# A change to a kernel

A Trainium2 kernel in raw Bass. Each change is traced through the code before it is run; then its result is given, and at the end why.

## The inputs

From the reference program:

~~~python
D_MODEL = 1024
BATCH = 1
SEQ = 256
DEPTH = 2
N_MIXERS = 2
N_META = 16
Q_BLOCK = 128
SB_HEADS = 16
SB_HEAD_DIM = D_MODEL // SB_HEADS
DIFF_HEAD_DIM = 64
DIFF_HEADS = D_MODEL // (2 * DIFF_HEAD_DIM)
ROPE_THETA = 10000.0
D_FF = 2816
N_EXPERTS = 8
TOP_K = 2
D_FF_EXPERT = 3584
NORM_EPS = 1e-6
N_SB = (DEPTH + 1) // 2
N_DIFF = DEPTH // 2
N_DENSE = (DEPTH + 1) // 2
N_MOE = DEPTH // 2
kernel_name = "hybrid_stickbreaking_diffattn_moe"
_drawn_inputs = setup_inputs
def setup_inputs(seed: int = 0) -> dict:
    key = jax.random.key(seed)
    ks = jax.random.split(key, 20)
    f32 = jnp.float32
    def w(k, shape, fan_in):
        return jax.random.normal(k, shape, f32) * (fan_in ** -0.5)
    return {
        "x": jax.random.normal(ks[0], (BATCH, SEQ, D_MODEL), f32),
        "meta_tokens": jax.random.normal(ks[1], (N_META, D_MODEL), f32),
        "norm_gains": 1.0 + 0.05 * jax.random.normal(ks[2], (DEPTH, 2, D_MODEL), f32),
        "sb_w_qkv": w(ks[3], (N_SB, D_MODEL, 3 * D_MODEL), D_MODEL),
        "sb_w_o": w(ks[4], (N_SB, D_MODEL, D_MODEL), D_MODEL),
        "diff_w_qkv": w(ks[5], (N_DIFF, D_MODEL, 3 * D_MODEL), D_MODEL),
        "diff_w_o": w(ks[6], (N_DIFF, D_MODEL, D_MODEL), D_MODEL),
        "diff_subln": 1.0 + 0.05 * jax.random.normal(ks[7], (N_DIFF, 2 * DIFF_HEAD_DIM), f32),
        "diff_lambda_q1": 0.1 * jax.random.normal(ks[8], (N_DIFF, DIFF_HEAD_DIM), f32),
        "diff_lambda_k1": 0.1 * jax.random.normal(ks[9], (N_DIFF, DIFF_HEAD_DIM), f32),
        "diff_lambda_q2": 0.1 * jax.random.normal(ks[10], (N_DIFF, DIFF_HEAD_DIM), f32),
        "diff_lambda_k2": 0.1 * jax.random.normal(ks[11], (N_DIFF, DIFF_HEAD_DIM), f32),
        "ffn_w_gate": w(ks[12], (N_DENSE, D_MODEL, D_FF), D_MODEL),
        "ffn_w_up": w(ks[13], (N_DENSE, D_MODEL, D_FF), D_MODEL),
        "ffn_w_down": w(ks[14], (N_DENSE, D_FF, D_MODEL), D_FF),
        "moe_router": w(ks[15], (N_MOE, D_MODEL, N_EXPERTS), D_MODEL),
        "moe_w_gate": w(ks[16], (N_MOE, N_EXPERTS, D_MODEL, D_FF_EXPERT), D_MODEL),
        "moe_w_up": w(ks[17], (N_MOE, N_EXPERTS, D_MODEL, D_FF_EXPERT), D_MODEL),
        "moe_w_down": w(ks[18], (N_MOE, N_EXPERTS, D_FF_EXPERT, D_MODEL), D_FF_EXPERT),
        "final_norm": 1.0 + 0.05 * jax.random.normal(ks[19], (D_MODEL,), f32),
    }
def setup_inputs(seed=0):
    import zlib
    import numpy as np
    out = dict(_drawn_inputs(seed))
    spreads = {}
    factors = {'diff_lambda_k1': 8.0, 'diff_lambda_q2': 8.0}
    for name, (base, spread) in spreads.items():
        noise = np.random.default_rng([zlib.crc32(name.encode()), seed]).standard_normal(out[name].shape)
        drawn = base * np.exp(spread * noise) if base else spread * noise
        out[name] = __import__('jax').numpy.asarray(drawn.astype(out[name].dtype))
    for name, factor in factors.items():
        out[name] = (out[name] * factor).astype(out[name].dtype)
    return out
~~~

## The kernel

This version passes the check below. Parts that the changes do not touch are left out, as marked.

~~~python
import math
from contextlib import ExitStack
import numpy as np
import concourse.bass as bass
from concourse import mybir
F32 = mybir.dt.float32
F32R = mybir.dt.float32r
BF16 = mybir.dt.bfloat16
I32 = mybir.dt.int32
ALU = mybir.AluOpType
ACT = mybir.ActivationFunctionType
AX_X = mybir.AxisListType.X
P = 128
D = 1024
KD = D // P
META = 16
SEQ = 256
L = META + SEQ
HD = 64
# ... lines 20 to 23 left out
E = 8
# ... lines 25 to 29 left out
CHUNK = 4096
WIDE = CHUNK // KD
HALF = WIDE // P * P
QT = SEQ // P
BANK = 512
# ... lines 35 to 49 left out
N_UP = -(-FF // WIDE)
# ... lines 51 to 55 left out
FC = FE // WIDE
# ... lines 57 to 60 left out
RAW_SLOTS, SPLIT_SLOTS = 11, 3
LENT = 2 * SPLIT_SLOTS
def places(rounds):
    return [(s, n) for n, r in enumerate(rounds) for s in r]
ROUND = range(RAW_SLOTS)
# ... lines 66 to 75 stand in the diff
SUMS = (4, 7, 5, 6)
O_BANKS = (0, 1, 2, 3, VT_BANK, SCORES[1], SCORES[1] + 1, PV_BANK)
BACKS = (0, 1, 4, 3, 5, 6, 2, 0)
D_SCORES, DV_BANK, TURN_BANK, WT_BANK, DO_BANK = 2, 4, 5, 6, 7
D_O_BANKS = (0, 0, 1, 1, DV_BANK, DV_BANK, D_SCORES, D_SCORES)
# ... lines 81 to 85 left out
PLACES = SEQ + 2 * E
# ... lines 87 to 99 left out
def constants():
# ... lines 101 to 104 left out
    before = (r[:, None] < r[None, :]).astype(np.float32)
# ... lines 106 to 112 left out
    slots = np.broadcast_to(np.arange(1, P + 1, dtype=np.float32), (P, P))
    numbers = np.broadcast_to(np.arange(E, dtype=np.float32), (P, E))
    earlier = np.arange(E)[None, :] < np.arange(E)[:, None]
# ... lines 116 to 122 left out
def build(nc, tokens, vectors, sb_qkv, sb_o, d_qkv, d_o, ffn_gate, ffn_up, ffn_down, router, moe_gate, moe_up, moe_down, final_norm,
          c_base, c_stick, c_diff, c_route, out):
    ctx = ExitStack()
    with ctx:
# ... lines 127 to 130 left out
        ps = ctx.enter_context(nc.psum_tensor("ps", [P, 8, BANK], F32))
# ... lines 132 to 176 left out
        def layer1(own):
# ... lines 178 to 180 left out
            for name in ("cos_q", "by_cos_q", "swap_q", "sq", "o"):
                b[name] = sb("head_" + name, [P, SEQ], where=own)
            for name in ("by_cos_k", "swap_k"):
                b[name] = sb("head_" + name, [P, L], where=own)
            b["sin_q"] = sb("head_sin_q", [P, SEQ], where=own)
            for name in ("vT", "v"):
                b[name] = sb("head_" + name, [P, 2, 3 * P], where=own)
            b["wT"] = sb("wT", [P, 3 * P + SEQ], where=own)
            return b
        def experts(own):
            b = {}
            for name, shape in (("tok", [P, QT, D]), ("sil", [P, BANK]), ("act", [P, BANK]), ("y", [P, D]),
                                ("pick", [P, QT, P]), ("pick_few", [P, QT, P])):
                b[name] = sb(name, shape, where=own)
            for name, width in (("payT", 3 * SEQ), ("gh", KD * P), ("gl", KD * P), ("eah", 2 * BANK), ("eal", 2 * BANK)):
# ... lines 196 to 202 stand in the diff
        sb("before_parts", [P, 16])
        xh, xl = phase(parts)
        sq3, raw_more = phase(lambda own: (sb("sq3", [P, 4 * BANK], where=own), sb("raw_more", [P, PIECE], where=own)))
        sb("overlay", [P, 2 * (KD * L + P - META)])
        b0, bf, b1, bm = phase(layer0), phase(feed_forward), phase(layer1), phase(experts)
# ... lines 208 to 255 left out
        y_ev, sc_done, acc_done = sem("y_ev"), sem("sc_done"), sem("acc_done")
# ... lines 257 to 259 left out
        wide_high, wide_low, few_y = sem("wide_high"), sem("wide_low"), sem("few_y")
        pick_of, pick_turned, pick_kept = sem("pick_of"), sem("pick_turned"), sem("pick_kept")
        few_gathered = sem("few_gathered")
        few_ready, few_used, few_sil, few_prod = sem("few_ready"), sem("few_used"), sem("few_sil"), sem("few_prod")
        few_turned, few_act_ready = sem("few_turned"), sem("few_act_ready")
# ... lines 265 to 280 left out
        at = {c: j for j, c in enumerate(unit_chunks)}
        def few_up_at(i):
            return CPU // FC * 2 * i - 2 if i else 0
        def few_down_at(i):
            return min(CPU // FC * 2 * i + 8, PIECES - 2)
        few_pieces = [None] * PIECES
        for i in range(FC):
            for half in range(2):
# ... lines 289 to 294 stand in the diff
            if s == 6:
                return raw_more[:]
            if 9 <= s < RAW_SLOTS:
                return flat[:, 0:PIECE] if s == 9 else sq3[:]
            part_, slot = (s - 7, SPLIT_SLOTS) if s < RAW_SLOTS else ((s - RAW_SLOTS) % 2, (s - RAW_SLOTS) // 2)
# ... lines 300 to 302 left out
        def few_piece(p):
            return raw_place(FEW_PLACES[p][0])
        def last_at(taken, s):
            return max([p for p, at_ in enumerate(taken) if at_[0] == s], default=None)
        def half_of(parts_, i):
            return parts_[:, i % 2 * BANK:(i % 2 + 1) * BANK]
# ... lines 309 to 315 left out
        def wide_in(a, few, p, first=False):
# ... lines 317 to 326 left out
        def raw_f(w):
            return w.bitcast(F32)
# ... lines 329 to 337 left out
        def _(sp):
# ... lines 339 to 357 left out
            def load_piece(e, to, s, kind, i, half):
                source = weights_of[kind][bass.ds(e * (FC * 2 * P) + P * (2 * i + half), P), :]
                sp.dma_start(to, source).then_inc(piece_landed[s], 16)
            def load_wide(a, e, few=None, first=False):
                taken = FIRST_PLACES if first else WIDE_PLACES
                for p, (s, n) in enumerate(taken):
# ... lines 364 to 377 left out
                    else:
                        sp.wait_ge(few_used, few * PIECES + last_at(FEW_PLACES, s) + 1)
# ... lines 380 to 404 left out
            def store(t, half):
                s = slice(half * BANK, (half + 1) * BANK)
                sp.dma_start(out[0, t * P:(t + 1) * P, s], bm["tok"][:, t, s]).then_inc(stores, 16)
# ... lines 408 to 417 left out
        def _(pool):
# ... lines 419 to 430 left out
            pool.dma_start(xn[:, 0:D], final_norm[None, :].to_broadcast([P, D])).then_inc(gain_in, 16)
        @block.scalar
        def _(act):
            def split_high(c):
# ... lines 435 to 439 left out
                act.copy(wh[:, c % 2, 0:n], raw[:, c % 3, 0:n]).then_inc(wh_ready, 1)
            def split_high_half(c, half):
# ... lines 442 to 446 left out
                act.copy(wh[:, c % 2, s], raw[:, c % 3, s]).then_inc(wh_ready if half else wh_half, 1)
# ... lines 448 to 462 left out
            def split_high_part(i):
                act.wait_ge(part_landed[i], 16)
                act.copy(part(wh, i), part(raw, i)).then_inc(part_high if i < 2 else wh_ready, 1)
# ... lines 466 to 481 left out
            act.copy(b0["stick"][:], soft_row[:, 0:2 * P]).then_inc(stick_ready, 1)
            act.copy(b0["mask"][:, 0:P + DIAG], soft_row[:, 2 * P:3 * P + DIAG]).then_inc(stick_ready, 1)
# ... lines 484 to 502 left out
            def pair_keep_high(p):
# ... lines 504 to 506 left out
                act.copy(b0["keep_h"][:], b0["soft"][:]).then_inc(kh_ready, 1)
            def pair_out_high(p):
                act.wait_ge(pv_done, p + 1)
                act.copy(b0["oh"][:, p * L:(p + 1) * L], ps[:, PV_BANK, 0:L]).then_inc(oh_ready, 1)
# ... lines 511 to 531 left out
            for i in range(N_UP):
                for f in range(4 * i, 4 * i + up_tiles(i)):
                    act.wait_ge(g_free, f + 1)
                    act.activation(xn3[:, f % 8, :], xn3[:, f % 8, :], ACT.Silu).then_inc(sil_ready, 1)
                split_high(C_UP + 2 * i + 2)
                for f in range(4 * i, 4 * i + up_tiles(i)):
                    act.wait_ge(prod_ready, f + 1)
                    act.copy(bf["ah"][:, f, :], xn3[:, f % 8, :]).then_inc(ah_ready, 1)
# ... lines 540 to 554 left out
            def head_out_high(n):
                act.wait_ge(sub_ready, n + 1)
                act.copy(b1["oh"][:, n * SEQ:(n + 1) * SEQ], b1["o"][:]).then_inc(oh_ready, 1)
            def head_weights(n):
# ... lines 559 to 562 left out
                act.copy(wT[:, 0:4 * P], ps[:, WT_BANK, :]).then_inc(wt_ev, 1)
                act.copy(wT[:, 4 * P:], ps[:, TURN_BANK, 3 * P:]).then_inc(wt_ev, 1)
# ... lines 565 to 578 left out
            def head_out(n):
# ... lines 580 to 582 left out
                act.copy(b1["o"][:], ps[:, DO_BANK, 0:SEQ]).then_inc(do_ev, 1)
                act.activation(b1["sq"][:], ps[:, DO_BANK, 0:SEQ], ACT.Square).then_inc(do_ev, 1)
            def head_values(n):
# ... lines 586 to 588 left out
                act.copy(b1["v"][:, n % 2, :], ps[:, TURN_BANK, 0:3 * P]).then_inc(v_ev, 1)
# ... lines 590 to 622 left out
            def unit_split(few, a, p, first=False):
                act.wait_ge(*wide_in(a, few, p, first))
                act.wait_ge(wh_used, split_free(a, p, first and p == 0))
                act.wait_ge(wl_ready, split_free(a, p, first and p == 0))
                act.copy(split_piece(wh, p), raw_piece(p, first)).then_inc(wh_ready, 1)
# ... lines 628 to 636 left out
            act.copy(bm["lgT"][:], ps[0:E, 7, 0:SEQ]).then_inc(lgT_ev, 1)
            square_tokens(3)
            act.wait_ge(tok_summed, 1)
            a_step(act.activation(small[:, 16:18], small[:, 14:16], ACT.Ln, bias=eps[:, 0:1], scale=1.0 / D))
            act.activation(small[:, 16:18], small[:, 16:18], ACT.Exp, scale=-0.5).then_inc(rooted, 1)
            for n in range(4, 8):
                act.wait_ge(back_done, n + 1)
                act.copy(bm["tok"][:, n % 2, (n - 4) // 2 * BANK:((n - 4) // 2 + 1) * BANK],
                         ps[:, BACKS[n], :]).then_inc(back_ev, 1)
            unit_split(0, 0, 1, first=True)
            def gathered_high(k, halves=(0, 1)):
                for h in halves:
                    act.wait_ge(gathered, k * 2 + h - 1)
                    s = slice(h * BANK, (h + 1) * BANK)
                    act.copy(bm["gh"][:, s], ps[:, 5 + h, :]).then_inc(gh_ready, 1)
            act.wait_ge(gap_ready, 1)
            act.activation(bm["one"][:, 5, :], bm["one"][:, 4, :], ACT.Exp).then_inc(gap_exp, 1)
            act.preload_act_table_set(SILU)
            gathered_high(1)
# ... lines 656 to 662 stand in the diff
                s = slice((1 + f % 2) * SEQ, (2 + f % 2) * SEQ)
                act.copy(bm["payT"][:, s], ps[:, 7, SEQ:2 * SEQ]).then_inc(pick_kept, 1)
            def few_out(u, f):
# ... lines 666 to 678 stand in the diff
                        few_tokens(f + 1)
                        turned_picks(f + 1)
            def output_out(a):
                act.wait_ge(w_used, (a + 1) * PIECES + C_MOE)
                for h in range(2):
                    act.copy(bm["gh"][:, h * BANK:(h + 1) * BANK], ps[:, 2 + h, :]).then_inc(wide_high, 1)
            def scale_tokens(n):
                act.wait_ge(rsT_scaled, 1)
                act.wait_ge(gathered, 2)
                part_ = bm["tok"][:, n % 2, n // 2 * BANK:(n // 2 + 1) * BANK]
                act.mul(part_, part_, rsT[:, n % 2:n % 2 + 1]).then_inc(tok_scaled, 1)
            def unit_body(u, few, a, scatter, first=False):
                def turned_high(i):
                    act.wait_ge(eT_done, a * FC + i + 1)
                    act.copy(half_of(bm["eah"], i), ps[:, 4, :]).then_inc(eah_ready, 1)
                for j, (kind, i) in enumerate(unit_chunks):
# ... lines 695 to 702 left out
                    if kind == "g":
# ... lines 704 to 706 left out
                        act.activation(bm["sil"][:], ps[:, 0, :], ACT.Silu).then_inc(esil_ready, 1)
                    if kind == "d" and i + 1 < FC:
                        if scatter and i + 1 == 3:
                            act.wait_ge(payT_done, u + 1)
                            act.copy(bm["payT"][:, 0:SEQ], ps[:, 7, 0:SEQ]).then_inc(payT_ev, 1)
# ... lines 712 to 730 left out
            def last_outputs(u, a):
                act.wait_ge(half_done, u + 1)
                act.copy(bm["gh"][:, 0:BANK], ps[:, 2, :]).then_inc(y_ev, 1)
                act.wait_ge(w_used, a * PIECES + PIECES + C_MOE)
                act.copy(bm["y"][:, BANK:2 * BANK], ps[:, 3, :]).then_inc(y_ev, 1)
# ... lines 736 to 754 left out
            def root_out(t):
                act.wait_ge(fin_sq, 2 * t + 2)
                act.wait_ge(fin_part, t + 1)
                act.activation(small[:, 10 + t:11 + t], small[:, 5 + 2 * t:6 + 2 * t], ACT.Sqrt, bias=small[:, 8 + t:9 + t],
                               scale=1.0 / D).then_inc(fin_root, 1)
# ... lines 760 to 765 left out
            act.mul(bm["tok"][:, 1, 0:BANK], bm["tok"][:, 1, 0:BANK], small[:, 13:14]).then_inc(fin_scaled, 1)
        @block.vector
        def _(dve):
            steps = [0]
            def step(ins):
                steps[0] += 1
                ins.then_inc(dve_step, 1)
                dve.wait_ge(dve_step, steps[0])
# ... lines 774 to 780 left out
            def gained_low(n, k):
                dve.wait_ge(xh_ready, KD * n + k + 1)
                s = slice(k * L, (k + 1) * L)
                dve.scalar_tensor_tensor(out=xl[:, s], in0=hT[:, k, :], scalar=vecs[:, n * KD + k:n * KD + k + 1],
                                         in1=raw_f(xh[:, s]), op0=ALU.mult, op1=ALU.subtract).then_inc(xl_ready, 1)
            def sum_squares(n):
# ... lines 787 to 789 left out
                dve.tensor_tensor(var[:], xn3[:, 0, :], xn3[:, 1, :], ALU.add).then_inc(square_sum, 1)
# ... lines 791 to 801 left out
            def add_tile(n, bank):
                dve.tensor_tensor(hT[:, n, :], hT[:, n, :], ps[:, bank, 0:L], ALU.add).then_inc(residual, 1)
# ... lines 804 to 848 left out
            def pair_softplus_sum(p):
# ... lines 850 to 852 left out
                dve.scalar_tensor_tensor(out=a, in0=ps[:, s0:s0 + 2, 0:SCW], scalar=0.0, in1=a,
                                         op0=ALU.max, op1=ALU.add).then_inc(soft_ready, 1)
            def pair_keep_low(p):
                dve.wait_ge(kh_ready, p + 1)
                dve.tensor_tensor(b0["keep_l"][:], b0["soft"][:], raw_f(b0["keep_h"][:]), ALU.subtract).then_inc(kl_ready, 1)
# ... lines 858 to 862 left out
            def pair_out_low(p):
                dve.wait_ge(oh_ready, p + 1)
                s = slice(p * L, (p + 1) * L)
                dve.tensor_tensor(b0["ol"][:, s], ps[:, PV_BANK, 0:L], raw_f(b0["oh"][:, s]), ALU.subtract).then_inc(ol_ready, 1)
# ... lines 867 to 963 left out
            def head_rotate(s, k):
# ... lines 965 to 975 left out
                dve.tensor_tensor(dst, dst, by_cos[:], ALU.add).then_inc(rope_done, 1)
# ... lines 977 to 980 left out
            def head_out_low(n):
                s = slice(n * SEQ, (n + 1) * SEQ)
                dve.wait_ge(oh_ready, KD + n + 1)
                dve.tensor_tensor(b1["ol"][:, s], b1["o"][:], raw_f(b1["oh"][:, s]), ALU.subtract).then_inc(ol_ready, 1)
# ... lines 985 to 997 left out
            def head_mix(n):
# ... lines 999 to 1002 left out
                for t in range(2):
# ... lines 1004 to 1006 left out
                    dve.scalar_tensor_tensor(out=p1, in0=p2, scalar=st[:, 12 + t:13 + t], in1=p1,
                                             op0=ALU.mult, op1=ALU.add).then_inc(mix_ready, 1)
# ... lines 1009 to 1038 left out
            def save_tokens(n):
# ... lines 1040 to 1042 left out
                dve.tensor_copy(bm["acc"][:, n % 2, n // 2 * BANK:(n // 2 + 1) * BANK], ps[:, BACKS[n], :]).then_inc(acc_ev, 1)
            for n in range(0, KD, 2):
# ... lines 1045 to 1050 left out
                dve.tensor_tensor(hT[:, n:n + 2, META:L], hT[:, n:n + 2, META:L], both, ALU.add).then_inc(residual, 2)
# ... lines 1052 to 1056 left out
            r, one, over, unit_f = bm["r"], bm["one"], bm["over"], bm["unit_f"]
# ... lines 1058 to 1061 left out
            slots, numbers = rcon[:, P:2 * P], rcon[:, 2 * P + E * E:]
# ... lines 1063 to 1072 left out
            dve.tensor_tensor(small[:, 14:16], small[:, 10:12], small[:, 12:14], ALU.add).then_inc(tok_summed, 1)
# ... lines 1074 to 1076 left out
            step(dve.tensor_scalar(small[:, 10:12], small[:, 14:16], 1.0 / D, EPS, ALU.mult, ALU.add))
# ... lines 1078 to 1080 left out
            step(dve.tensor_scalar(small[:, 18:20], small[:, 18:20], -0.5, 1.5, ALU.mult, ALU.add))
# ... lines 1082 to 1085 left out
            step(dve.scalar_tensor_tensor(out=bm["pos"][:, :, 0:E],
                                          in0=ps[:, 7, PLACES:PLACES + QT * E].rearrange("p (t e) -> p t e", e=E), scalar=1.0,
                                          in1=sel, op0=ALU.add, op1=ALU.mult))
            posp = bm["pos"][:, :, 0:E]
            def pick(u):
                for t in range(QT):
# ... lines 1092 to 1100 stand in the diff
                ins.then_inc(pick_of, 1)
            for t in range(QT):
                ins = dve.tensor_scalar(bm["pick"][:, t, :], slots, bm["pos"][:, t, 0:1], rsT[:, t:t + 1],
                                        ALU.is_equal, ALU.mult)
            ins.then_inc(pick_ready, 1)
            more, drawn = over[:, 0], bm["sort"][:, 2]
# ... lines 1107 to 1109 left out
            step(dve.tensor_reduce(gap, apart, AX_X, ALU.add))
            dve.tensor_tensor(gap, gap, rsT[:, 0:QT], ALU.mult).then_inc(gap_ready, 1)
            def gathered_low(k, halves=(0, 1)):
                for h in halves:
                    s = slice(h * BANK, (h + 1) * BANK)
                    dve.wait_ge(gh_ready, k * 2 + h - 1)
                    dve.tensor_tensor(bm["gl"][:, s], ps[:, 5 + h, :], raw_f(bm["gh"][:, s]), ALU.subtract).then_inc(gl_ready, 1)
            gathered_low(1, (0,))
            unit_split(0, 1, first=True)
            gathered_low(1, (1,))
            unit_split(0, 2, first=True)
# ... lines 1121 to 1126 stand in the diff
                step(dve.tensor_tensor(fuller, middle.unsqueeze(1).broadcast_to([P, SORTED, SORTED]),
                                       middle.unsqueeze(2).broadcast_to([P, SORTED, SORTED]), ALU.subtract))
                step(dve.tensor_tensor(fuller, fuller, ahead[:, 1:, 1:], ALU.is_gt))
# ... lines 1130 to 1138 stand in the diff
            def count_units():
                unit_of, holds = bm["sort"][:, 0], bm["sort"][:, 1]
                of, listed = (bm["rank"][:, 1, n, 0:SORTED, 0:SORTED] for n in range(2))
                by_unit = [bm["rank"][:, 0, t, 0:SORTED, 0:SORTED] for t in range(QT)]
                dve.memset(unit_f[:], 0.0)
                dve.wait_ge(counted, 1)
                dve.tensor_tensor(of, unit_of[:, 1:].unsqueeze(1).broadcast_to([P, SORTED, SORTED]),
                                  numbers[:, 1:].unsqueeze(2).broadcast_to([P, SORTED, SORTED]), ALU.is_equal)
                step(dve.tensor_tensor(posm, posp, holds.unsqueeze(1).broadcast_to([P, QT, E]), ALU.subtract))
                for t in range(QT):
                    ins = dve.tensor_tensor(by_unit[t], of, posp[:, t, 1:].unsqueeze(1).broadcast_to([P, SORTED, SORTED]), ALU.mult)
                step(ins)
                for t in range(QT):
                    dve.tensor_reduce(bm["pos_of"][:, t, 1:E], by_unit[t], AX_X, ALU.add)
# ... lines 1153 to 1160 left out
            def list_units():
# ... lines 1162 to 1168 left out
                dve.tensor_copy(bm["unit_i"][:], unit_f[0:1, :]).then_inc(routed, 1)
# ... lines 1170 to 1179 left out
                    ins = dve.scalar_tensor_tensor(out=bm["gate"][:, t, 0:E], in0=top2[:, t], scalar=g2[:, t:t + 1],
                                                   in1=gat[:, t], op0=ALU.mult, op1=ALU.add)
# ... lines 1182 to 1184 left out
                        ins = dve.tensor_tensor_reduce(over[:, 10 + 5 * j + t], over[:, 2 + j], bm["gate"][:, t, 0:E],
                                                       1.0, 0.0, ALU.mult, ALU.add, bm["gate_of"][:, t, E + j:E + j + 1])
# ... lines 1187 to 1189 left out
                    ins = dve.tensor_tensor(by_unit[t], of, bm["gate"][:, t, 1:].unsqueeze(1).broadcast_to([P, SORTED, SORTED]),
                                            ALU.mult)
# ... lines 1192 to 1199 left out
            def add(done, t, half, bank, gate_at):
                dve.wait_ge(sc_done, done)
                a = bm["acc"][:, t, half * BANK:(half + 1) * BANK]
                dve.scalar_tensor_tensor(out=a, in0=ps[:, bank, :], scalar=bm["gate_of"][:, t, gate_at], in1=a,
                                         op0=ALU.mult, op1=ALU.add).then_inc(acc_done, 1)
# ... lines 1205 to 1207 left out
            def add_few(f, t):
                for half in range(2):
                    add(8 * f + 8 + 2 * t + half + 1, t, half, (3, 7)[half], slice(2 * f + 1, 2 * f + 2))
            def last_outputs(u):
                dve.wait_ge(y_ev, u * 2 + 1)
                dve.tensor_tensor(bm["gl"][:, 0:BANK], ps[:, 2, :], raw_f(bm["gh"][:, 0:BANK]), ALU.subtract).then_inc(y_low, 1)
                for n, done in enumerate((1, 3, 2, 4)):
                    add(u * 4 + done, n // 2, n % 2, SUMS[2 * (n % 2) + n // 2], bass.ds(u, 1))
            def wide_out(a):
                for h in range(2):
                    s = slice(h * BANK, (h + 1) * BANK)
                    dve.wait_ge(wide_high, 2 * a + h + 1)
                    dve.tensor_tensor(bm["gl"][:, s], ps[:, 2 + h, :], raw_f(bm["gh"][:, s]), ALU.subtract).then_inc(wide_low, 1)
            def few_body(u, f):
                wide_out(f)
                for i in range(FC):
# ... lines 1224 to 1234 stand in the diff
                    if i in (1, 2):
                        add_wide(f, i - 1)
                    if f and i in (3, 4):
                        add_few(f - 1, i - 3)
                    if u < LAST and i in (4, 5):
                        gathered_low(f + 2, (i - 4,))
            def unit_body(u, a, scatter, first=False):
                def turned_low(i):
                    dve.wait_ge(eah_ready, a * FC + i + 1)
                    dve.tensor_tensor(half_of(bm["eal"], i), ps[:, 4, :], raw_f(half_of(bm["eah"], i)),
                                      ALU.subtract).then_inc(eal_ready, 1)
                for j, (kind, i) in enumerate(unit_chunks):
# ... lines 1247 to 1251 left out
                    if kind == "u":
# ... lines 1253 to 1256 left out
                        dve.tensor_tensor(bm["act"][:], bm["sil"][:], ps[:, 1, :], ALU.mult).then_inc(eprod_ready, 1)
# ... lines 1258 to 1302 left out
                dve.scalar_tensor_tensor(out=bm["tok"][:, t, s], in0=bm["acc"][:, t, s], scalar=small[:, 12 + t:13 + t],
                                         in1=xn[:, s], op0=ALU.mult, op1=ALU.mult).then_inc(fin_ready, 1)
            for t in range(QT):
                dve.wait_ge(fin_sq, 2 * t + 1)
                dve.tensor_scalar(small[:, 8 + t:9 + t], small[:, 4 + 2 * t:5 + 2 * t], 1.0 / D, EPS, ALU.mult,
                                  ALU.add).then_inc(fin_part, 1)
            dve.wait_ge(gain_in, 16)
            dve.tensor_tensor(bm["tok"][:, 1, 0:BANK], bm["acc"][:, 1, 0:BANK], xn[:, 0:BANK], ALU.mult).then_inc(fin_gained, 1)
# ... lines 1311 to 1320 left out
        def _(pe):
            def chunk_products(c, tiles, k_tiles, ncols, outp, highs, lows, tile_free, last_done,
# ... lines 1323 to 1338 left out
                for m in range(tiles):
                    for k in range(k_tiles):
                        w = low[:, k * ncols + m * P:k * ncols + (m + 1) * P]
                        ins = pe.matmul(outp(m), w, highs(k), start=False, stop=last and k == k_tiles - 1,
                                        skip_group_check=True)
# ... lines 1344 to 1391 left out
            def pair_masks(p):
# ... lines 1393 to 1400 left out
                for j in range(2):
                    pe.matmul(ps[:, s0 + j, 0:DIAG], ident_b, strict, start=True, stop=False, skip_group_check=True)
                    pe.matmul(ps[:, s0 + j, KT1[1]:KT1[1] + P], ident_b, strict[:, KT2[2]:], start=False, stop=False,
                              skip_group_check=True)
# ... lines 1405 to 1413 left out
            def pair_sums(p):
# ... lines 1415 to 1417 left out
                for name in ("keep_h", "keep_l"):
                    if name == "keep_l":
                        pe.wait_ge(kl_ready, p + 1)
                    for j in range(2):
                        keep = b0[name][:, j, :]
                        pe.matmul(ps[:, s0 + j, 0:SCW], neg_from, keep[:, 0:SCW], start=False, stop=False,
                                  skip_group_check=True)
# ... lines 1425 to 1437 left out
            def pair_out(p):
# ... lines 1439 to 1442 left out
                for t, (first, col, width) in enumerate(KEY_TILES):
                    for j in range(2):
                        rows_ = slice(HD * j, HD * j + HD)
                        ins = pe.matmul(ps[rows_, PV_BANK, first:L], b0["v"][:, p % 2, t * P + HD * j:t * P + HD * j + HD],
                                        b0["att"][:, j, col:col + width], start=(t == 0), stop=(t == 2),
                                        skip_group_check=True)
# ... lines 1449 to 1463 left out
            def out_part(n, k0, k1):
                c = C_SB_O + n // 4
                high, low, bank = wh[:, c % 2, :], wl[:, c % 2, :], O_BANKS[n]
                for k in range(k0, k1):
# ... lines 1468 to 1470 left out
                    ins = pe.matmul(ps[:, bank, 0:L], high[:, s], b0["ol"][:, t], start=False, stop=False,
                                    skip_group_check=True)
                    if k == KD - 1 and n % 4 == 3:
                        ins.then_inc(wh_used, 1)
                    ins = pe.matmul(ps[:, bank, 0:L], low[:, s], b0["oh"][:, t], start=False, stop=(k == KD - 1),
                                    skip_group_check=True)
# ... lines 1477 to 1539 left out
            for m in range(KD):
                for k in range(NF - 4 * (N_DOWN - 1)):
                    s, f = slice(k * D + m * P, k * D + (m + 1) * P), 4 * (N_DOWN - 1) + k
                    pe.matmul(ps[:, m, 0:L], high[:, s], bf["ah"][:, f, :], start=False, stop=False, skip_group_check=True)
                    ins = pe.matmul(ps[:, m, 0:L], high[:, s], bf["al"][:, f, :], start=False, stop=False,
                                    skip_group_check=True)
                    if m == KD - 1 and f == NF - 1:
                        ins.then_inc(wh_used, 1)
                    ins = pe.matmul(ps[:, m, 0:L], low[:, s], bf["ah"][:, f, :], start=False, stop=(f == NF - 1),
                                    skip_group_check=True)
                tile_signal(ins, add_done, m, KD)
            def head_tile(s, tile):
# ... lines 1552 to 1554 left out
                out_ = ps[:, head_bank(s, tile), 0:width]
# ... lines 1556 to 1626 left out
            def head_out(n):
# ... lines 1628 to 1633 left out
                out_ = ps[:, DO_BANK, 0:SEQ]
                pe.matmul(out_, v[:, 0:P], wT[:, 0:2 * P], start=True, stop=False, skip_group_check=True)
                pe.matmul(out_, v[:, P:2 * P], wT[:, 2 * P:4 * P], start=False, stop=False, skip_group_check=True)
                pe.matmul(out_[:, P:], v[:, 2 * P:], wT[:, 4 * P:], start=False, stop=True,
                          skip_group_check=True).then_inc(do_done, 1)
            def head_sum(n):
# ... lines 1640 to 1642 left out
                pe.matmul(ps[:, DO_BANK, SEQ:2 * SEQ], ones, b1["sq"][:], start=True, stop=True).then_inc(sub_sum, 1)
            def d_out_part(n, k0, k1):
                c = C_D_O + n // 4
                high, low = wh[:, c % 2, :], wl[:, c % 2, :]
                out_ = ps[:, D_O_BANKS[n], n % 2 * SEQ:(n % 2 + 1) * SEQ]
# ... lines 1648 to 1741 left out
            pe.matmul(ps[:, 7, PLACES + E:PLACES + 3 * E], ones, sel[:, 0:1].broadcast_to([P, QT, E]), start=False, stop=False,
                      skip_group_check=True)
            pe.matmul(ps[:, 7, PLACES + 2 * E:PLACES + 3 * E], ones, sel[:, 1], start=False, stop=True,
                      skip_group_check=True).then_inc(pos_done, 1)
            def gather(half):
                for f in range(4 * half, 4 * half + 4):
                    for t in range(QT):
                        ins = pe.matmul(ps[:, 5 + f // 4, f % 4 * P:(f % 4 + 1) * P], bm["tok"][:, t, f * P:(f + 1) * P],
# ... lines 1750 to 1753 left out
            gather(0)
            gather(1)
            def gather_few(f):
                pe.wait_ge(pick_of, f + 1)
# ... lines 1758 to 1767 stand in the diff
                    pe.wait_ge(acc_done, 8 * f - 4)
                for n, name in enumerate(("pick", "pick_few")):
                    for t in range(QT):
                        ins = pe.transpose(ps[:, 7, n * SEQ + t * P:n * SEQ + (t + 1) * P], bm[name][:, t, :], ident)
                ins.then_inc(pick_turned, 1)
            def scatter_wide(f, half):
# ... lines 1774 to 1777 left out
                s = slice(half * BANK, (half + 1) * BANK)
                for t in range(QT):
                    if half:
                        pe.wait_ge(acc_done, before_ + t + 1)
                    to = bm["payT"][:, t * P:(t + 1) * P]
                    pe.matmul(ps[:, (3, 7)[t], :], to, bm["gh"][:, s], start=True, stop=False)
                    pe.matmul(ps[:, (3, 7)[t], :], to, bm["gl"][:, s], start=False, stop=True).then_inc(sc_done, 1)
            def scatter_few(f, t, banks, before_):
                pe.wait_ge(few_y, f + 1)
# ... lines 1787 to 1795 stand in the diff
                gh, gl = bm["gh"], bm["gl"]
                def up(i, kind):
                    bank = 0 if kind == "g" else 1
                    if i:
                        pe.wait_ge(esil_ready if kind == "g" else eprod_ready, a * FC + i)
                    for p in (2 * at[kind, i], 2 * at[kind, i] + 1):
# ... lines 1802 to 1805 left out
                        for k in range(KD // 2):
                            w, s = high[:, k * WIDE:(k + 1) * WIDE], slice((k0 + k) * P, (k0 + k + 1) * P)
# ... lines 1808 to 1816 left out
                def down(i, pieces):
                    ah, al = half_of(bm["eah"], i), half_of(bm["eal"], i)
                    pe.wait_ge(eal_ready, a * FC + i + 1)
                    if i == 0 and not scatter and a:
                        pe.wait_ge(few_y, a)
# ... lines 1822 to 1897 left out
                payT = bm["payT"]
# ... lines 1899 to 1901 left out
                for t in range(QT):
                    to = payT[:, t * P:(t + 1) * P]
                    pe.matmul(ps[:, SUMS[t], :], to, gh[:, 0:BANK], start=True, stop=False)
                    pe.matmul(ps[:, SUMS[t], :], to, gl[:, 0:BANK], start=False, stop=True).then_inc(sc_done, 1)
                pe.wait_ge(y_ev, u * 2 + 2)
                for t in range(QT):
                    pe.matmul(ps[:, SUMS[2 + t], :], raw_f(payT[:, t * P:(t + 1) * P]), bm["y"][:, BANK:2 * BANK],
                              start=True, stop=True).then_inc(sc_done, 1)
            def few_body(u, f):
                def up(i, half):
                    p = few_up_at(i) + 2 * half
                    out_, few = ps[:, i % 2, :], bm["few"]
                    pe.wait_ge(*few_in(f + 1, f, p))
                    pe.wait_ge(*few_in(f + 1, f, p + 1))
# ... lines 1916 to 1924 stand in the diff
                                      skip_group_check=True)
                    gate.then_inc(few_used, 1)
                    up_.then_inc(few_used, 1)
                def turn(i):
# ... lines 1929 to 1935 stand in the diff
                def down(i, half):
                    p = few_down_at(i) + half
                    if half == 0:
                        pe.wait_ge(few_act_ready, f * FC + i + 1)
                        if i == 0:
# ... lines 1941 to 1951 stand in the diff
                up(0, 0)
                up(0, 1)
                for i in range(1, FC):
                    up(i, 0)
# ... lines 1956 to 1996 left out
    columns = np.zeros((P, 48), np.float32)
# ... lines 1998 to 2004 left out
def by_piece(name, w):
# ... lines 2006 to 2009 left out
    elif name == "diff_w_qkv":
        turned = w[:, :, 0:2 * D].reshape(-1, D, 2 * D // HD, 2, 2, 16).transpose(0, 1, 2, 4, 3, 5)
# ... lines 2012 to 2033 left out
~~~

## The check

Each version is built for the chip and then run in the instruction-level simulator with its race detector on. The run must end, and the outputs must be finite and agree with the reference within bounds. A version can fail by a data race, a semaphore race, a deadlock, NaN or inf, wrong values, a read of memory that it has not written, or a refusal by the build. The simulator fills memory that was never written with NaN and refuses most reads of bytes that still belong to an earlier tile. The race detector takes semaphore waits and drains, with what follows from them, as order. Queue order serves between TensorE's matmuls and transposes, except in the row-tile case below; on another engine it does not order a compute instruction's write after an earlier compute instruction's read, whatever the distance. It also counts as data races, when nothing orders them, two engines on one PSUM bank and 32-partition quadrant, reads included; two matmuls from different row tiles of one tiling mode into one bank and quadrant; and two Pool instructions in which different Q7 cores both read or both write the same 16 partitions, the cores being counted from each operand's start partition. A wait on an engine's compute instruction covers its earlier compute instructions. Most reads of SBUF or PSUM bytes last written under another tensor's name are refused, padding included.

## Change 1, to the kernel above

~~~diff
--- before.py
+++ after.py
@@ -66,10 +66,13 @@
 WIDE_PLACES = places(((8, 9, 10, *range(8)), ROUND, range(10), range(10)))
 FIRST_PLACES = places((ROUND, ROUND, range(10), range(10)))
 FEW_PLACES = places(((10, *range(10), *range(RAW_SLOTS, RAW_SLOTS + LENT)), range(9), range(8), range(8)))
-MAX_UNITS = E + 4
+MAX_UNITS = E + 5
 SMALL_UNITS = (1, 3, 5, 7)
 SMALL = P // 2
 FEW = len(SMALL_UNITS)
+TINY = P // 4
+TINY_AT = 0
+TINY_COLS = WIDE // 2
 WIDE_UNITS = E - FEW
 SORTED = E - 1
 LAST = E - 1
@@ -196,7 +199,7 @@
                 b[name] = sb(name, [P, width], F32R, where=own)
             for name, shape in (("acc", [P, QT, D]), ("rank", [P, 2, QT, E, E]), ("lgT", [E, SEQ]), ("r", [P, 10, QT, E]),
                                 ("one", [P, 8, QT]), ("pos", [P, QT, E]), ("gate", [P, QT, E]), ("pos_of", [P, QT, MAX_UNITS]), ("gate_of", [P, QT, MAX_UNITS]),
-                                ("over", [P, 32, E]), ("few", [P, KD * SMALL]), ("few_act", [P, 2, 4 * SMALL]), ("sort", [P, 6, E]), ("unit_f", [P, 16])):
+                                ("over", [P, 32, E]), ("few", [P, KD * SMALL]), ("few_act", [P, 2, 4 * SMALL]), ("sort", [P, 7, E]), ("unit_f", [P, 16])):
                 b[name] = sb(name, shape, where=own)
             b["unit_i"] = sb("unit_i", [1, 16], I32, where=own)
             return b
@@ -289,6 +292,10 @@
                 few_pieces[few_up_at(i) + 2 * half] = ("g", i, half)
                 few_pieces[few_up_at(i) + 2 * half + 1] = ("u", i, half)
                 few_pieces[few_down_at(i) + half] = ("d", i, half)
+        def held(f):
+            return TINY if f == TINY_AT else SMALL
+        def few_cols(f):
+            return TINY_COLS if f == TINY_AT else WIDE
         def raw_place(s):
             if s < 6:
                 return raw[:, s // 2, s % 2 * PIECE:(s % 2 + 1) * PIECE]
@@ -656,7 +663,8 @@
             unit_split(0, 0, 2, first=True)
             def few_tokens(f):
                 act.wait_ge(few_gathered, f + 1)
-                act.copy(bm["few"][:], ps[:, 5, :]).then_inc(few_ready, 1)
+                n = KD * held(f)
+                act.copy(bm["few"][:, 0:n], ps[:, 5, 0:n]).then_inc(few_ready, 1)
             def turned_picks(f):
                 act.wait_ge(pick_turned, f + 1)
                 act.copy(bm["payT"][:, 0:SEQ], ps[:, 7, 0:SEQ])
@@ -666,13 +674,14 @@
                 act.wait_ge(few_used, (f + 1) * PIECES)
                 if f:
                     act.wait_ge(sc_done, 8 * f + 4)
-                act.copy(bm["y"][:, 0:BANK], ps[:, 2, :]).then_inc(few_y, 1)
+                act.copy(bm["y"][:, 0:few_cols(f)], ps[:, 2, 0:few_cols(f)]).then_inc(few_y, 1)
             def few_body(u, f):
                 for i in range(FC):
                     act.wait_ge(few_used, f * PIECES + few_up_at(i) + 4)
                     if i:
                         act.wait_ge(few_prod, f * FC + i)
-                    act.activation(bm["sil"][SMALL:, :], ps[0:SMALL, i % 2, :], ACT.Silu).then_inc(few_sil, 1)
+                    n = few_cols(f)
+                    act.activation(bm["sil"][SMALL:, 0:n], ps[0:SMALL, i % 2, 0:n], ACT.Silu).then_inc(few_sil, 1)
                     if u < LAST and i in (4, 5):
                         gathered_high(f + 2, (i - 4,))
                     if u < LAST and i == 6:
@@ -1092,9 +1101,10 @@
                     ins = dve.tensor_scalar(bm["pick"][:, t, :], slots, bm["pos_of"][:, t, bass.ds(u, 1)], None, ALU.is_equal)
                 ins.then_inc(pick_ready, 1)
             def pick_pair(u):
+                n = held(u // 2)
                 for t in range(QT):
-                    for h in range(2):
-                        ins = dve.tensor_scalar(bm["pick_few"][:, t, h * SMALL:(h + 1) * SMALL], slots[:, 0:SMALL],
+                    for h in range(P // n):
+                        ins = dve.tensor_scalar(bm["pick_few"][:, t, h * n:(h + 1) * n], slots[:, 0:n],
                                                 bm["pos_of"][:, t, u + 1:u + 2], None, ALU.is_equal)
                 for t in range(QT):
                     ins = dve.tensor_scalar(bm["pick"][:, t, :], slots, bm["pos_of"][:, t, u:u + 1], None, ALU.is_equal)
@@ -1121,6 +1131,7 @@
             def sort_experts():
                 unit_of, holds, order, few = bm["sort"][:, 0], bm["sort"][:, 1], bm["sort"][:, 3, 1:], bm["sort"][:, 4, 1:]
                 middle = drawn[:, 1:]
+                tiny, turned = bm["sort"][:, 5, 1:], bm["sort"][:, 6, 1:]
                 fuller = bm["rank"][:, 0, 0, 0:SORTED, 0:SORTED]
                 dve.tensor_copy(unit_of, numbers)
                 dve.memset(holds, float(P))
@@ -1130,9 +1141,12 @@
                 step(dve.tensor_reduce(order, fuller, AX_X, ALU.add))
                 dve.tensor_scalar(few, order, SORTED - FEW - 0.5, None, ALU.is_gt)
                 step(dve.tensor_scalar(unit_of[:, 1:], order, 2.0, 2.0, ALU.mult, ALU.add))
+                dve.tensor_scalar(tiny, order, SORTED - 1.5, float(TINY - SMALL), ALU.is_gt, ALU.mult)
                 dve.tensor_scalar(holds[:, 1:], few, float(SMALL - P), float(P), ALU.mult, ALU.add)
-                step(dve.scalar_tensor_tensor(out=unit_of[:, 1:], in0=few, scalar=float(-SORTED), in1=unit_of[:, 1:],
-                                              op0=ALU.mult, op1=ALU.add))
+                step(dve.tensor_scalar(turned, order, -4.0, float(2 * SORTED - 3), ALU.mult, ALU.add))
+                step(dve.tensor_tensor(turned, turned, few, ALU.mult))
+                dve.tensor_tensor(holds[:, 1:], holds[:, 1:], tiny, ALU.add)
+                step(dve.tensor_tensor(unit_of[:, 1:], unit_of[:, 1:], turned, ALU.add))
                 step(dve.tensor_tensor(more, drawn, holds, ALU.is_gt))
                 step(dve.tensor_tensor_scan(over[:, 1], more, more, 0.0, ALU.add, ALU.max))
                 dve.tensor_tensor(over[:, 1], over[:, 1], more, ALU.mult).then_inc(counted, 1)
@@ -1224,11 +1238,17 @@
                     dve.wait_ge(few_sil, f * FC + i + 1)
                     if i:
                         dve.wait_ge(few_turned, f * FC + i)
-                    dve.tensor_tensor(bm["act"][SMALL:, :], bm["sil"][SMALL:, :], ps[SMALL:, i % 2, :],
+                    n = few_cols(f)
+                    dve.tensor_tensor(bm["act"][SMALL:, 0:n], bm["sil"][SMALL:, 0:n], ps[SMALL:, i % 2, 0:n],
                                       ALU.mult).then_inc(few_prod, 1)
                     dve.wait_ge(few_turned, f * FC + i + 1)
-                    turned = ps[:, 4, :].rearrange("p (k s) -> p k s", s=P)[:, :, SMALL:]
-                    dve.tensor_copy(bm["few_act"][:, i % 2, :].rearrange("p (k s) -> p k s", s=SMALL), turned).then_inc(few_act_ready, 1)
+                    turned = ps[:, 4, 0:n].rearrange("p (k s) -> p k s", s=P)[:, :, SMALL:]
+                    if f == TINY_AT:
+                        few_act = bm["few_act"][:, i % 2, 0:4 * TINY].rearrange("p (h k s) -> p k h s", h=2, s=TINY)
+                        turned = turned.rearrange("p k (h s) -> p k h s", s=TINY)
+                    else:
+                        few_act = bm["few_act"][:, i % 2, :].rearrange("p (k s) -> p k s", s=SMALL)
+                    dve.tensor_copy(few_act, turned).then_inc(few_act_ready, 1)
                     if u < LAST and i == 0:
                         dve.wait_ge(pick_turned, f + 1)
                         pick_pair(u + 1)
@@ -1758,10 +1778,11 @@
                 pe.wait_ge(tok_scaled, 2 * QT)
                 if f:
                     pe.wait_ge(gl_ready, 2 * f + 1)
+                n = held(f)
                 for k in range(KD):
                     for t in range(QT):
-                        ins = pe.matmul(ps[:, 5, k * SMALL:(k + 1) * SMALL], bm["tok"][:, t, k * P:(k + 1) * P],
-                                        bm["pick_few"][:, t, 0:SMALL], start=(t == 0), stop=(t == QT - 1), skip_group_check=True)
+                        ins = pe.matmul(ps[:, 5, k * n:(k + 1) * n], bm["tok"][:, t, k * P:(k + 1) * P],
+                                        bm["pick_few"][:, t, 0:n], start=(t == 0), stop=(t == QT - 1), skip_group_check=True)
                 ins.then_inc(few_gathered, 1)
             def turn_picks(f):
                 if f:
@@ -1787,9 +1808,13 @@
                 for half in range(2):
                     if before_:
                         pe.wait_ge(acc_done, before_ + half + 1)
-                    s = slice(half * SMALL, (half + 1) * SMALL)
-                    to = raw_f(bm["payT"][s, (1 + f % 2) * SEQ + t * P:(1 + f % 2) * SEQ + (t + 1) * P])
-                    pe.matmul(ps[:, banks[half], :], to, bm["y"][s, 0:BANK], start=True, stop=True).then_inc(sc_done, 1)
+                    held_, n = held(f), few_cols(f)
+                    for q in range(WIDE // n):
+                        s = slice((half * (WIDE // n) + q) * held_, (half * (WIDE // n) + q + 1) * held_)
+                        to = raw_f(bm["payT"][s, (1 + f % 2) * SEQ + t * P:(1 + f % 2) * SEQ + (t + 1) * P])
+                        ins = pe.matmul(ps[:, banks[half], q * n:(q + 1) * n], to, bm["y"][s, 0:n], start=True, stop=True,
+                                        skip_group_check=True)
+                    ins.then_inc(sc_done, 1)
             pe.nop().then_inc(payT_done, E)
             pe.nop().then_inc(half_done, E)
             def unit_body(u, a, scatter, first=False):
@@ -1916,9 +1941,19 @@
                     if half == 0 and i >= 2:
                         pe.wait_ge(few_prod, f * FC + i - 1)
                     for k in range(KD // 2):
-                        to = slice((half * (KD // 2) + k) * SMALL, (half * (KD // 2) + k + 1) * SMALL)
+                        to = slice((half * (KD // 2) + k) * held(f), (half * (KD // 2) + k + 1) * held(f))
                         s = slice(k * WIDE, (k + 1) * WIDE)
                         first_, last_ = half == 0 and k == 0, half == 1 and k == KD // 2 - 1
+                        if f == TINY_AT:
+                            for q in range(2):
+                                s = slice(k * WIDE + q * TINY_COLS, k * WIDE + (q + 1) * TINY_COLS)
+                                gate = pe.matmul(out_[q * TINY:(q + 1) * TINY, 0:TINY_COLS], few[:, to], few_piece(p)[:, s],
+                                                 start=first_, stop=last_, skip_group_check=True)
+                            for q in range(2):
+                                s = slice(k * WIDE + q * TINY_COLS, k * WIDE + (q + 1) * TINY_COLS)
+                                up_ = pe.matmul(out_[(2 + q) * TINY:(3 + q) * TINY, 0:TINY_COLS], few[:, to], few_piece(p + 1)[:, s],
+                                                start=first_, stop=last_, skip_group_check=True)
+                            continue
                         gate = pe.matmul(out_[0:SMALL, :], few[:, to], few_piece(p)[:, s], start=first_, stop=last_,
                                       skip_group_check=True)
                         up_ = pe.matmul(out_[SMALL:, :], few[:, to], few_piece(p + 1)[:, s], start=first_, stop=last_,
@@ -1929,7 +1964,7 @@
                     pe.wait_ge(few_prod, f * FC + i + 1)
                     if i:
                         pe.wait_ge(few_act_ready, f * FC + i)
-                    for k in range(4):
+                    for k in range(few_cols(f) // P):
                         s = slice(k * P, (k + 1) * P)
                         ins = pe.transpose(ps[:, 4, s], bm["act"][:, s], ident)
                     ins.then_inc(few_turned, 1)
@@ -1941,11 +1976,12 @@
                             pe.wait_ge(wide_low, 2 * f + 2)
                     pe.wait_ge(*few_in(f + 1, f, p))
                     for k in range(2):
-                        to = slice((half * 2 + k) * SMALL, (half * 2 + k + 1) * SMALL)
+                        held_, n = held(f), few_cols(f)
+                        to = slice((half * 2 + k) * held_, (half * 2 + k + 1) * held_)
                         first_, last_ = i == 0 and half == 0 and k == 0, i == FC - 1 and half == 1 and k == 1
-                        for h in range(2):
-                            s = slice(k * D + h * BANK, k * D + (h + 1) * BANK)
-                            ins = pe.matmul(ps[h * SMALL:(h + 1) * SMALL, 2, :], bm["few_act"][:, i % 2, to], few_piece(p)[:, s],
+                        for h in range(D // n):
+                            s = slice(k * D + h * n, k * D + (h + 1) * n)
+                            ins = pe.matmul(ps[h * held_:(h + 1) * held_, 2, 0:n], bm["few_act"][:, i % 2, to], few_piece(p)[:, s],
                                             start=first_, stop=last_, skip_group_check=True)
                     ins.then_inc(few_used, 1)
                 pe.wait_ge(few_ready, f + 1)
~~~

### Trace

1. The hunks, in order.
   - Constants: `MAX_UNITS` goes from 12 to 13; `TINY` = 32, `TINY_AT` = 0, `TINY_COLS` = 256 (`WIDE` = 4096/8 = 512).
   - `experts`: `sort` grows from 6 to 7 rows; `over` stays at 32.
   - Helpers: `held(f)` is 32 or 64, `few_cols(f)` is 256 or 512.
   - ScalarE: narrower copies from bank 5 to `few`, bank 2 to `y`, and Silu from banks 0/1 to `sil`.
   - `pick_pair`: four copies of 32 slots for f=0, else two of 64.
   - `sort_experts`: new rows `tiny` and `turned`, new `unit_of` and `holds` arithmetic.
   - VectorE `few_body`: narrower product, permuted copy from bank 4 to `few_act`.
   - TensorE: `gather_few`, `scatter_few`, `up`, `turn` and `down` use the new sizes. `scatter_few` now issues `WIDE // n` matmuls per bank.

2. Expert numbering. `SORTED` = 7 and `FEW` = 4, so `few` is 1 for order 3..6. `turned` is -4·order + 11, masked by `few`. The sum 2·order + 2 + 11 - 4·order gives 7, 5, 3, 1 for orders 3, 4, 5, 6. Orders 0, 1, 2 give 2, 4, 6. Every number is used once. `tiny` is -32 only for order 6, hence unit 1, hence f=0, with `holds` 64 - 32 = 32. Capacity and unit agree.

3. Are the new VectorE steps ordered? `tiny` and `holds` are issued before `step(... turned ...)`, whose wait covers the engine's earlier instructions. The next step multiplies `turned`. `holds` plus `tiny` then reads finished values, and the step on `unit_of` covers it before `more` reads `holds`. Rows 5 and 6 fit in the 7-row `sort` and are written before they are read.

4. `MAX_UNITS` = 13. `pos_of` and `gate_of` grow with it, and `unit_f` has 16 columns. If the hidden loop runs j to 4, `over[:, 10 + 5 * j + t]` reaches 31, inside 32. Any other field of that stride of 5 stands in left-out lines, as do the loop bounds, so nothing can be concluded there.

5. Picks. `pick_pair(0)` has n=32 and h=0..3, filling columns 0:32, 32:64, 64:96 and 96:128 of `pick_few`. `pick_pair(2)` has held(1)=64, h=0,1. In `few_body(u, f)` with u=1, f=0, `pick_pair(u + 1)` is `pick_pair(2)`, the pair for f=1, which matches. The slot numbers compared are `slots[:, 0:n]` each time.

6. Gather for f=0: k=0 writes bank 5 columns 0:32, k=7 writes 224:256. Each block is its own two-matmul group with `start=(t == 0)` and finishes before the next one opens, and TensorE matmuls land in issue order. The copy takes `ps[:, 5, 0:256]`, all of it written.

7. Up, f=0. For k=0, half=0, gate q=0 writes partitions 0:32 and q=1 writes 32:64; up writes 64:96 and 96:128, columns 0:256. Could the four `start=True` matmuls clear each other? The Trainium skill's PSUM page limits a first matmul's clearing to the bank and the quadrants it writes; these are four distinct quadrants. All contract 128 rows, so no row tiles differ, and the column starts 0/32/64/96 are legal. The last `gate` and `up_` carry the two `few_used` increments as before.

8. Silu reads `ps[0:64]` into `sil[64:, 0:256]`; the product lands in `act[64:, 0:256]`. Partition 64 + 32q + s holds token s, hidden column 256q + c. `turn` makes two transposes. Bank 4 column k·128 + 64 + 32q + s then holds hidden tile 2q + k. The destination pattern `(h k s)` places it at 64q + 32k + s = (2q+k)·32 + s. `down` reads `(half * 2 + k) * 32`, so half = q and the data match. Both patterns have three free dimensions and equal shape [128, 2, 2, 32].

9. Down, f=0: h=0..3 writes partitions 32h:32h+32 of bank 2, columns 0:256, from weight columns k·1024 + 256h. The last h=3 output is 96:128. Accumulation stays inside one quadrant per h, with one `start` at i=0, half=0, k=0 and one stop at the end. Contraction is over 128 partitions, so again there are no separate row tiles. `few_out` copies exactly the 256 columns written.

10. Scatter, f=0. Here `held_` = 32, n = 256, `WIDE // n` = 2.
    - half=0, q=0: `s` = 0:32, output `ps[:, banks[0], 0:256]`.
    - half=0, q=1: `s` = 32:64, output `ps[:, banks[0], 256:512]`.
    - half=1, q=0: `s` = 64:96, output `ps[:, banks[1], 0:256]`.
    - half=1, q=1: `s` = 96:128, output `ps[:, banks[1], 256:512]`.
    The values are right: y rows 32(2·half + q) hold output columns 512·half + 256q, and `payT` rows repeat the picks in each quadrant.

11. Are q=0 and q=1 ordered? Both operands `to` and `bm["y"][s, 0:n]` start at partition 0 for the first matmul and 32 for the second, contracting 32 rows each. They therefore sit in different row tiles of the same 32-row tiling mode. Both name all 128 output partitions of the same bank, so all four quadrants coincide. Disjoint columns do not help, since a collision goes by bank and quadrant. The only wait, `pe.wait_ge(acc_done, before_ + half + 1)`, is before the q loop, and the only increment, `ins.then_inc(sc_done, 1)`, is after it.

12. Could TensorE issue order close this? Program order is given for matmuls in general, but the skill's PSUM page excepts writes from different row tiles into one bank, says software must synchronise them, and reports collision errors or wrong sums. The check names the same exception. No line between the two matmuls waits for the first to finish, so this is a fault on every schedule.

13. Before the change each bank got one matmul: rows 0:64 into `banks[0]`, rows 64:128 into `banks[1]`. That form remains for f=1..3, where `WIDE // n` = 1. Within one call, only the new f=0 path puts two row tiles in one bank.

14. Weighing. Routing, layouts and accumulation groups hold in the printed lines. The hidden `over` fields leave a small chance of an earlier refusal. The certain fault is the unordered pair of 32-row matmuls in `scatter_few(0, ...)`, which the race detector should report as a PSUM data race.

Verdict before the run: it fails with a data race (chance of passing: 5 in 100).

### Result

The version failed with a data race.

~~~text
PsumBankConflict: PSUM bank conflict (core 0): PE WRITE(ps) and the earlier PE WRITE(ps) both use PSUM bank 3, partitions 0-31, and nothing orders them: the earlier instruction is PE instruction #5162 and engine PE is only synchronized with PE instructions through #5145. PSUM collision: two Tensor Engine matmuls from different row tiles (stationary operands at SBUF partitions 0 and 32, tiling mode 32x128) write the same PSUM bank quadrant (partitions 0-127 and 0-127) without ordering. The PE array runs different row tiles of one tiling mode concurrently; on trn2 this is NRT error 1004 (PSUM_COLLISION) at 4 or more fp32 columns per matmul and silently wrong sums at 1-2 columns.
Prior Instruction I-12297 :  PE Matmult wait:S[acc_done]>=7 out=[dt.float32@ps_set+1536:[[4096, 128], [1, 256]]] in=[dt.float32@y_set:[[1024, 32], [1, 256]], dt.float32@payT_set+256:[[768, 32], [1, 128]]] start_tensor_calc=True stop_tensor_calc=True tile_size=(32, 128) tile_position=(0, 0) 
Current Instruction I-12298 :  PE Matmult out=[dt.float32@ps_set+1792:[[4096, 128], [1, 256]]] in=[dt.float32@y_set+32768:[[1024, 32], [1, 256]], dt.float32@payT_set+24832:[[768, 32], [1, 128]]] start_tensor_calc=True stop_tensor_calc=True tile_size=(32, 128) tile_position=(32, 0)  update:S[sc_done]++1
~~~

## Trying a fix

Steps 11 and 12 found this. Matmul I-12297 is `scatter_few(0, 0, ...)` with half 0 and q=0: stationary partition 0, bank 3 from offset 1536. I-12298 is q=1: stationary partition 32, offset 1792, same bank and quadrants. One repair is to make q=1 wait for q=0's completion.

~~~diff
--- before.py
+++ after.py
@@ -1815,6 +1815,9 @@
                         ins = pe.matmul(ps[:, banks[half], q * n:(q + 1) * n], to, bm["y"][s, 0:n], start=True, stop=True,
                                         skip_group_check=True)
+                        if q + 1 < WIDE // n:
+                            ins.then_inc(payT_done, 1)
+                            pe.wait_ge(payT_done, E - 2 * QT + 2 * t + half + 1)
                     ins.then_inc(sc_done, 1)
-            pe.nop().then_inc(payT_done, E)
+            pe.nop().then_inc(payT_done, E - 2 * QT)
             pe.nop().then_inc(half_done, E)
             def unit_body(u, a, scatter, first=False):
~~~

Each q=0 matmul raises `payT_done`, and q=1 waits for 5, 6, 7 and 8 in turn. The nop gives 4 instead of `E`, so the total before the scattered units is again 8, below their waits at `u + 1`. No semaphore is added and `sc_done` keeps its counts. The risk is a left-out wait or increment of `payT_done` below 8, likely absent since the nop covers those units, or a later fault that the collision hid. Chance of passing: 84 in 100.

The patched version passed the check.

The run confirms that a wait on the q=0 matmul, within the check, orders each pair; the patched version was not run on a chip. This cures the fault and keeps the 32-row form. It gives up the overlap of the two row tiles in all four pairs for f=0. That nothing else raises or awaits `payT_done` below 8, and that `scatter_few(0, ...)` is called for t=0 before t=1, as the targets 5 to 8 need, rested on left-out lines; the pass supports both without showing them. The two edits in the diff were not tested apart.

## Why change 1 failed

The deciding rule is in the check's text and the Trainium skill's PSUM page: queue order does not serve across different row tiles of one tiling mode, and a collision counts per bank and quadrant, so disjoint columns do not help.

In the passing kernel 64-row tiles also occur, but within a call each half had its own bank, and where `before_` is set a wait on `acc_done` stood before each matmul; the calls that set it are left out.

A chip would be harmed (not run): at 256 fp32 columns the page and message give PSUM_COLLISION, error 1004.

The trace in hindsight. Steps 10 to 12 decided it, and they hold on the missing order between the two matmuls. Step 11 has one false phrase: "The only wait, `pe.wait_ge(acc_done, before_ + half + 1)`, is before the q loop". The printed `pe.wait_ge(few_y, f + 1)` also stands before it; neither separates the pair. Step 4 rested on left-out lines about `over`; that the patched version, with `over` unchanged, passes settles that doubt for the check. Step 5 assumed the call with u=1, f=0, which is not printed.

To carry over. When one matmul is split into several with shorter contractions at different start partitions, check whether any of them writes the same PSUM bank and quadrant as another matmul from a different row tile of that tiling mode, with no wait between the two; TensorE queue order and disjoint columns do not protect different row tiles.
